# A change to a kernel

A Trainium2 kernel in raw Bass. Each change is traced through the code before it is run; then its result is given, and at the end why.

## The inputs

From the reference program:

~~~python
D_MODEL = 1024
BATCH = 1
SEQ = 1024
DEPTH = 1
DEC_BATCH = 8
DEC_SEQ = 1
PAST_LEN = 8192
PAGE_SIZE = 128
MIX_WIDTH = D_MODEL
SSM_WIDTH = MIX_WIDTH // 2
CONV_WIDTH = MIX_WIDTH - SSM_WIDTH
SSM_GROUP = 16
N_SSM_GROUPS = SSM_WIDTH // SSM_GROUP
SSM_STATE = 64
CONV_K = 3
CONV_HEADS = 8
D_FF = 2816
IN_PROJ_WIDTH = SSM_WIDTH + 3 * CONV_WIDTH
EPS = 1e-6
DT_MIN = 1e-3
DT_MAX = 1e-1
kernel_name = "hymba_s5_shortconv_macaron_step"
~~~

The reference program's inputs, by name, type and shape:

~~~text
x_prompt: float32 [1, 1024, 1024]
x_sample: float32 [8, 1, 1024]
state_ssm_re: float32 [1, 8, 32, 64]
state_ssm_im: float32 [1, 8, 32, 64]
state_conv: float32 [1, 8, 2, 512]
ffn1_norm: float32 [1, 1024]
ffn1_w_gate: float32 [1, 1024, 2816]
ffn1_w_up: float32 [1, 1024, 2816]
ffn1_w_down: float32 [1, 2816, 1024]
mix_norm: float32 [1, 1024]
w_in: float32 [1, 1024, 2048]
ssm_lambda_re: float32 [1, 32, 64]
ssm_lambda_im: float32 [1, 32, 64]
ssm_log_dt: float32 [1, 32]
ssm_b_re: float32 [1, 32, 64, 16]
ssm_b_im: float32 [1, 32, 64, 16]
ssm_c_re: float32 [1, 32, 16, 64]
ssm_c_im: float32 [1, 32, 16, 64]
ssm_d: float32 [1, 512]
ssm_w_glu: float32 [1, 512, 512]
ssm_b_glu: float32 [1, 512]
conv_w: float32 [1, 3, 512]
w_out: float32 [1, 1024, 1024]
ffn2_norm: float32 [1, 1024]
ffn2_w_gate: float32 [1, 1024, 2816]
ffn2_w_up: float32 [1, 1024, 2816]
ffn2_w_down: float32 [1, 2816, 1024]
final_norm: float32 [1024]
~~~

## The kernel

This version passes the check below. Parts that the changes do not touch are left out, as marked.

~~~python
from contextlib import ExitStack
import numpy as np
import concourse.bass as bass
from concourse import mybir
F32 = mybir.dt.float32
F32R = mybir.dt.float32r
ALU = mybir.AluOpType
ACT = mybir.ActivationFunctionType
P = 128
D = 1024
DC = D // P
SEQ = 1024
DEC = 8
S8 = 8
NK = SEQ // S8
NT = SEQ + DEC
TB = 3
TW = NT // TB
QW = TW // 4
XN = TB * DC
FF = 2816
NF = FF // P
W = 512
WC = W // P
# ... lines 25 to 31 left out
YC = DEC + NK
# ... lines 33 to 37 left out
class Unit:
    def __init__(self, slot, before):
        self.slot, self.before = slot, before
    def full(self, bank):
        return 3 * self.before + bank + 1
    def at(self, step):
# ... lines 44 to 62 stand in the diff
    add("buffer", 1)
# ... lines 64 to 71 left out
    for j in range(4):
        add(("y", j), j % 2)
    add("states", 0)
# ... lines 75 to 87 stand in the diff
WEIGHTED += [("glu", j) for j in range(WC)]
# ... lines 89 to 94 stand in the diff
def hybrid_trunk(nc, a, o):
    ctx = ExitStack()
    def sb(name, shape, dt=F32, stack=ctx):
        return stack.enter_context(nc.sbuf_tensor(name, shape, dt))
    def sem(name):
        return ctx.enter_context(nc.semaphore(name))
    def dram(name, shape):
        return nc.dram_tensor(name, shape, F32, kind="Internal").ap()
    with ctx:
        HT = sb("HT", [P, DC, NT])
        RAW = sb("RAW", [P, 3, D])
        WH = sb("WH", [P, 3, D], F32R)
        WL = sb("WL", [P, 3, D], F32R)
        IDENT = sb("IDENT", [P, P])
        ONES = sb("ONES", [P, P])
# ... lines 110 to 112 left out
        EPSC = sb("EPSC", [P, 1])
# ... lines 114 to 119 left out
        RQ = sb("RQ", [QW, 2 * TB, 4])
# ... lines 121 to 131 left out
        HH = sb("HH", [P, 2, NT], F32R)
        HL = sb("HL", [P, 2, NT], F32R)
# ... lines 134 to 139 left out
        R = sb("R", [P, NT])
# ... lines 141 to 157 left out
        XH = sb("XH", [P, DC, NT], F32R)
        XL = sb("XL", [P, DC, NT], F32R)
# ... lines 160 to 186 left out
        AB = [[ctx.enter_context(nc.psum_tensor(f"bank{s}{b}", [P, 512], F32)) for b in range(3)] for s in range(2)]
        DB = [ctx.enter_context(nc.psum_tensor(f"bank_down{b}", [P, 512], F32)) for b in range(2)]
        UD = dram("u_scratch", [W, NT])
# ... lines 190 to 192 left out
        banks_full = [sem("banks_full_0"), sem("banks_full_1")]
        banks_free = [sem("banks_free_0"), sem("banks_free_1")]
        raw_full = [sem(f"raw_full_{s}") for s in range(3)]
        w_hi = [sem(f"w_hi_{s}") for s in range(3)]
        w_split = [sem(f"w_split_{s}") for s in range(3)]
# ... lines 198 to 202 left out
        x_in = [sem(f"x_in_{s}") for s in range(S8 + 1)]
# ... lines 204 to 209 left out
        xt_free = sem("xt_free")
# ... lines 211 to 217 stand in the diff
        sums_done = sem("sums_done")
        rt_done = sem("rt_done")
# ... lines 220 to 225 stand in the diff
        b_in = sem("b_in")
# ... lines 227 to 259 left out
        def cols(tb):
# ... lines 261 to 267 stand in the diff
        x_rows = a["x_prompt"].rearrange("b (k s) d -> (b k) s d", s=S8)
        xs_rows = a["x_sample"].rearrange("b t d -> (b t) d")
        w_in = a["w_in"][0]
        def columns(w, n, k=DC):
            return w.rearrange("(c p) m -> p c m", p=P)[:, 0:k, n * P:(n + 1) * P] if isinstance(n, int) \
                else w.rearrange("(c p) m -> p c m", p=P)[:, 0:k, bass.ds(n * P, P)]
        def weights_of(name):
            what, j = name
            if what == "glu":
                return columns(a["ssm_w_glu"][0], j, WC)
            first = {"u": 0, "xc": W, "gb": 2 * W, "gc": 3 * W}[what] // P
            return columns(w_in, first + j)
        def down_rows(w, f):
            return w[f * P:(f + 1) * P, :] if isinstance(f, int) else w[bass.ds(f * P, P), :]
        @block.sync
        def _(sp):
# ... lines 284 to 296 stand in the diff
            for s in range(2, S8):
                sp.dma_start(X[:, s, :], x_rows[:, s, :]).then_inc(x_in[s], 16)
            sp.dma_start(XD[:, :], xs_rows).then_inc(x_in[S8], 16)
            load(1, 0, columns(a["ffn1_w_up"][0], 0))
# ... lines 301 to 314 stand in the diff
            def store_u(j):
                unit = UNITS[("u", j)]
                sp.wait_ge(banks_free[unit.slot], unit.full(2))
# ... lines 318 to 336 left out
            ug = UD.rearrange("(g c) n -> c g n", c=C16)
# ... lines 338 to 368 left out
            sp.wait_ge(banks_full[unit.slot], unit.full(2))
# ... lines 370 to 378 left out
            sp.dma_start(o["conv_prompt"][0, 0], VO[DEC:DEC + 2, :]).then_inc(small_out, 16)
# ... lines 380 to 388 stand in the diff
            sp.dma_start(GF[:, :], a["final_norm"].rearrange("(o d) -> o d", o=1).to_broadcast([P, D])).then_inc(gf_in, 16)
            y_rows = o["y_prompt"].rearrange("b (k s) d -> (b k) s d", s=S8)
            for s in range(S8 + 1):
# ... lines 392 to 399 left out
        def _(pe):
            def product3(out, wh, wl, xh, xl, first, last):
                pe.matmul(out, wh, xh, start=first, stop=False)
                pe.matmul(out, wh, xl, start=False, stop=False)
                return pe.matmul(out, wl, xh, start=False, stop=last)
            def bank_wait(unit, b):
                if isinstance(unit.before, int) and unit.before == 0:
# ... lines 407 to 412 stand in the diff
                else:
# ... lines 414 to 429 stand in the diff
                    if x_wait is not None:
                        pe.wait_ge(*x_wait[tb])
                    bank_wait(unit, tb)
                    if down is not None:
                        pe.wait_ge(h_ready, 3 * down[0] + tb + 1)
# ... lines 435 to 486 stand in the diff
                    step(i * 2 + 1, 0)
                    step(i * 2 + 2, 1)
                step(NF - 1, 0)
            pe.wait_ge(const_done, 3)
            def x_transpose(s):
                pe.wait_ge(x_in[s], 16)
                for h in range(2):
                    if s > 0:
                        pe.wait_ge(xt_free, 2 * s + h - 1)
                    for c in range(4 * h, 4 * h + 4):
# ... lines 497 to 499 left out
                        else:
# ... lines 501 to 512 stand in the diff
                for s in spreads:
                    x_spread(s)
            def parameters():
                pe.wait_ge(par_set, 3)
                pe.wait_ge(xt_free, 2 * (S8 + 1))
# ... lines 518 to 527 left out
            x_next((3,), (2,))
# ... lines 529 to 537 stand in the diff
                bank_wait(unit, b)
# ... lines 539 to 541 left out
                last.then_inc(banks_full[unit.slot], 1)
            for n in range(8, 12):
                unit, b = UNITS[("tab", n // 3)], n % 3
                bank_wait(unit, b)
# ... lines 546 to 604 left out
            last.then_inc(banks_full[unit.slot], 3)
# ... lines 606 to 610 left out
            for j in range(WC):
                project(UNITS[("glu", j)], WEIGHTS[("glu", j)], ZH, ZL, WC, x_wait=zw if j == 0 else None)
                if j >= 1:
# ... lines 614 to 620 stand in the diff
            for tb in range(TB):
                down_block(d, d % 2, tb)
            for s in range(S8 + 1):
                unit = UNITS[("out", s)]
                bank_wait(unit, 2)
                last_col = (s + 1) * NK if s < S8 else NT
                pe.wait_ge(down_free, TILES * d + DC * -(-last_col // TW))
# ... lines 628 to 631 left out
                last.then_inc(banks_full[unit.slot], 3)
        @block.scalar
        def _(act):
# ... lines 635 to 641 stand in the diff
            def h_hi(d, par, tb, wait):
# ... lines 643 to 645 left out
                act.activation(HH[:, par, cols(tb)], T[:, cols(tb)], ACT.Copy).then_inc(hi_done, 1)
            def upper(k, i):
# ... lines 648 to 654 stand in the diff
                        act.wait_ge(down_free, TILES * d + DC * tb + c + 1)
                        if i >= 3:
                            block, q = divmod(i - 3, DC)
                            act.wait_ge(acc_done, (DC - 1) * (TB * (k - 1) + block) + max(q, 1))
                        act.activation(SQ[:, (i % 3) * TW:(i % 3 + 1) * TW], HT[:, c, cols(tb)], ACT.Square
                                       ).then_inc(sq_done, 1)
# ... lines 661 to 672 stand in the diff
                squares(0, 0, DC)
                squares(1, 0, 5)
# ... lines 675 to 704 stand in the diff
                        h_hi(f + down, par, tb, (banks_free[1], uu.at(f).full(tb)))
                def step(f, par):
                    split_hi(1, f + wu, unit=uu.at(f - 1))
                    if isinstance(f, int) and f == 1:
# ... lines 709 to 719 stand in the diff
# ... lines 720 to 730 left out
# ... lines 731 to 741 stand in the diff
# ... lines 742 to 744 left out
                act.activation(JUNK[0:m, :], src, ACT.Square, accum_out=SS[0:m, s, 0:1]).then_inc(sq_x, 1)
                act.wait_ge(sq_x, s + 1)
# ... lines 747 to 756 stand in the diff
            split_hi(0, 0)
            for s in range(2, 5):
                x_rms(s)
                x_spread(s - 1)
            for i in range(DC):
                upper(0, i)
            x_rms(5)
# ... lines 764 to 770 left out
            for s in range(6, S8 + 1):
                x_spread(s)
# ... lines 773 to 804 stand in the diff
                act.wait_ge(banks_full[unit.slot], unit.full(b))
                take(act, unit, b)
                if n < 8:
                    act.activation(WT[:, 2 * n:2 * n + 2, :, :].rearrange("p g r n -> p (g r n)"), AB[unit.slot][b][:, :],
                                   ACT.Copy).then_inc(banks_free[unit.slot], 1)
                else:
                    if n == 8:
                        act.wait_ge(disc_p, 5)
                    src = AB[unit.slot][b][0:32, :].rearrange("p (g n) -> p g n", n=P)
# ... lines 814 to 828 left out
            for c in range(WC):
# ... lines 830 to 842 left out
                if c == 0:
                    for n, items in enumerate(V_BANKS):
# ... lines 845 to 847 left out
                        src = AB[vu.slot][b][:, 0:len(items) * YC].rearrange("p (q n) -> p q n", n=YC)
# ... lines 849 to 887 left out
            for j in range(WC):
                unit = UNITS[("glu", j)]
                for tb in range(TB):
                    act.wait_ge(banks_full[unit.slot], unit.full(tb))
# ... lines 892 to 894 left out
                    act.activation(S[:, cols(tb)], AB[unit.slot][tb][:, 0:TW], ACT.Sigmoid, bias=BG[:, j:j + 1]
                                   ).then_inc(banks_free[unit.slot], 1)
                for tb in range(TB):
# ... lines 898 to 911 stand in the diff
                m = NK if s < S8 else DEC
                act.wait_ge(banks_full[unit.slot], unit.full(2))
# ... lines 914 to 922 left out
        def _(dve):
            def f(t):
                return t.bitcast(F32)
            def split_lo(slot, n, k=DC):
                dve.wait_ge(w_hi[slot], n + 1)
                dve.tensor_tensor(WL[:, slot, 0:k * P], RAW[:, slot, 0:k * P], f(WH[:, slot, 0:k * P]), ALU.subtract
                                  ).then_inc(w_split[slot], 1)
            def h_lo(d, par, tb):
                dve.wait_ge(hi_done, 3 * d + tb + 1)
                dve.tensor_tensor(HL[:, par, cols(tb)], T[:, cols(tb)], f(HH[:, par, cols(tb)]), ALU.subtract
                                  ).then_inc(h_ready, 1)
# ... lines 934 to 941 left out
            def add_block(d, tb, scale=0.5):
                for j in range(DC):
                    add_tile(d, tb, j, scale)
# ... lines 945 to 954 stand in the diff
                    dve.reciprocal(RQ[:, n, :], RQ[:, n, :]).then_inc(rcp_done, 1)
                    dve.wait_ge(rcp_done, n + 1)
                    for q in range(4):
                        at = tb * TW + q * QW
                        dve.tensor_scalar(R[0:QW, at:at + QW], IDENT[0:QW, 0:QW], RQ[:, n, q:q + 1], None, ALU.mult
                                          ).then_inc(diag_done, 1)
                for tb in range(TB):
                    for j in range(DC):
                        add_tile(d, tb, j, scale)
                        if tb > 0 and j == 5:
# ... lines 965 to 978 stand in the diff
                    dve.wait_ge(banks_full[1], uu.at(n).full(tb))
                    dve.wait_ge(banks_free[0], ug.at(n).full(tb))
# ... lines 981 to 987 stand in the diff
                    split_lo(1, n + wu)
                    split_lo(2, n + (down - 1))
                    for tb in range(TB):
                        add_block(n + (down - 1), tb)
                        mul(n, tb)
                        if tb == 0:
# ... lines 994 to 1001 stand in the diff
# ... lines 1002 to 1012 left out
                split_lo(1, n + wu)
                split_lo(2, n + down - 1)
# ... lines 1015 to 1025 stand in the diff
                    last = dve.tensor_copy(LRI[:, n, :], DB[0][:, 32 * n:32 * n + GP])
# ... lines 1027 to 1029 left out
                for ri in range(2):
                    dve.wait_ge(par_full, 2 + ri)
                    for g2 in range(2):
                        half = slice(g2 * NS, (g2 + 1) * NS)
                        src = DB[1 - ri][half, :].rearrange("p (g e c) -> p g e c", e=2, c=C16)[:, :, g2, :]
                        dve.tensor_scalar(CA[half, :, ri, 0:C16], src, (1.0, -1.0)[ri], None, ALU.mult).then_inc(c_done, 1)
# ... lines 1036 to 1038 left out
            def x_tile(s):
# ... lines 1040 to 1047 left out
                dve.tensor_scalar(R[0:m, s * P:s * P + m], IDENT[0:m, 0:m], RS[0:m, s:s + 1], None, ALU.mult
                                  ).then_inc(diag_x, 1)
# ... lines 1050 to 1060 stand in the diff
            for s in range(2, 5):
                x_tile(s)
            x_scaled(0, 2)
            x_tile(5)
            x_tile(6)
            x_scaled(1, 5)
            x_tile(7)
# ... lines 1068 to 1078 stand in the diff
                    split_lo(2, DOWNC)
            unit = UNITS[("tab", 3)]
            dve.wait_ge(banks_free[unit.slot], unit.full(2))
# ... lines 1082 to 1152 left out
            for j in range(WC):
                unit = UNITS[("glu", j)]
                for tb in range(TB):
                    dve.wait_ge(banks_free[unit.slot], unit.full(tb))
                    dve.wait_ge(h_ready, 3 * (DOWNS + j - 1) + tb + 1)
# ... lines 1158 to 1161 left out
                if j < 2:
                    next_lo(("glu", j + 2))
# ... lines 1164 to 1176 stand in the diff
            for s in range(S8 + 1):
# ... lines 1178 to 1181 left out
                dve.tensor_tensor(SS[0:m, s, 0:1], SS[0:m, s, 0:1], SS[0:m, s, 1:2], ALU.add).then_inc(ss_sum, 1)
# ... lines 1183 to 1194 left out
        def _(pool):
# ... lines 1196 to 1203 left out
            pool.memset(ONES[:, :], 1.0).then_inc(const_done, 1)
            pool.memset(EPSC[:, :], EPS).then_inc(const_done, 1)
# ... lines 1206 to 1212 left out
                           ).then_inc(par_in, 16)
# ... lines 1214 to 1224 stand in the diff
                        i, n = DC * tb + c, TB * (k - 1) + tb
                        pool.wait_ge(sq_done, XN * (k - 1) + i + 1)
                        square = lambda j: SQ[:, (j % 3) * TW:(j % 3 + 1) * TW]
                        if c == 1:
                            ins = pool.tensor_tensor(R[:, cols(tb)], square(i - 1), square(i), ALU.add)
                        else:
                            pool.wait_ge(acc_done, (DC - 1) * n + c - 1)
                            ins = pool.tensor_tensor(R[:, cols(tb)], R[:, cols(tb)], square(i), ALU.add)
                        ins.then_inc(acc_done, 1)
                lower(k, 0, XN)
# ... lines 1235 to 1238 left out
            for ri, name in enumerate(("ssm_c_re", "ssm_c_im")):
                src = a[name][0].rearrange("(q g) c p -> (g c) q p", q=4)
# ... lines 1241 to 1415 left out
    for name, shape in _OUTS:
# ... lines 1417 to 1420 left out
~~~

## The check

Each version is built for the chip and then run in the instruction-level simulator with its race detector on. The run must end, and the outputs must be finite and agree with the reference within bounds. A version can fail by a data race, a semaphore race, a deadlock, NaN or inf, wrong values, a read of memory that it has not written, or a refusal by the build. The simulator fills memory that was never written with NaN and refuses most reads of bytes that still belong to an earlier tile.

## Change 1, to the kernel above

~~~diff
--- before.py
+++ after.py
@@ -44,19 +44,22 @@
         return Unit(self.slot, self.before + step)
 def plan():
     units, used, weights, loaded = {}, [0, 0], {}, [0, 0, 0]
-    def add(name, slot, weighted=False, times=1):
+    def weigh(name, slot, times=1):
+        weights[name] = (slot, loaded[slot])
+        loaded[slot] += times
+    def add(name, slot, weighted=False, times=1, weights_in=None):
         units[name] = Unit(slot, used[slot])
         used[slot] += times
         if weighted:
-            weights[name] = loaded[slot]
-            loaded[slot] += times
-    for n in range(3):
-        add(("rms", n), 1)
+            weigh(name, slot if weights_in is None else weights_in, times)
     add("gate1", 0, True, NF)
     add("up1", 1, True, NF)
-    add("norm2", 1)
-    for j in range(WC):
-        add(("u", j), j % 2, True)
+    weigh("down1", 2, NF - 1)
+    weigh("last1", 0)
+    for j, slot in enumerate((2, 1, 0, 1)):
+        add(("u", j), j % 2, True, weights_in=slot)
+    weigh("downc", 2, WC)
+    weigh("downs", 2, WC - 1)
     for n in range(4):
         add(("tab", n), n % 2)
     add("carried", 0)
@@ -75,13 +78,21 @@
     add("vout", 1)
     for j in range(WC):
         add(("glu", j), j % 2, True)
-    add("norm3", 1)
+    weigh("last_s", 1)
+    weigh("up2_first", 2)
+    weigh("down2", 2, NF - 1)
     add("gate2", 0, True, NF)
-    add("up2", 1, True, NF)
+    add("up2", 1)
+    weigh("up2_rest", 1, NF - 1)
+    used[1] += NF - 1
+    weigh("last2", 0)
     for s in range(S8 + 1):
         add(("out", s), s % 2)
     return units, weights
 UNITS, WEIGHTS = plan()
+FIRST_UP = {"1": WEIGHTS["up1"], "2": WEIGHTS["up2_first"]}
+UP = {"1": WEIGHTS["up1"][1], "2": WEIGHTS["up2_rest"][1] - 1}
+GATE = {"1": WEIGHTS["gate1"][1], "2": WEIGHTS["gate2"][1]}
 WEIGHTED = [("u", j) for j in range(WC)]
 for _c in range(WC):
     WEIGHTED += [("xc", _c), ("gc", _c), ("gb", _c)]
@@ -89,6 +100,9 @@
 DOWN1, DOWNC, DOWNS, DOWN2 = 0, NF, NF + WC, NF + 2 * WC
 ND = 2 * NF + 2 * WC
 TILES = TB * DC
+def down_weights(d):
+    special = {NF - 1: "last1", DOWNS + WC - 1: "last_s", ND - 1: "last2"}
+    return WEIGHTS[special[d]] if isinstance(d, int) and d in special else (2, d)
 V_ITEMS = 2 * GP
 V_BANKS = [list(range(b, min(b + 3, V_ITEMS))) for b in range(0, V_ITEMS, 3)]
 Y_BANKS = [[0, 1, 2], [3, 4, 5], [6, 7]]
@@ -211,7 +225,7 @@
         par_full = sem("par_full")
         par_free = sem("par_free")
         xn_hi = sem("xn_hi")
-        xn_ready = sem("xn_ready")
+        xn_low = [sem("xn_low_pool"), sem("xn_low_dve")]
         xn_tmp = sem("xn_tmp")
         sq_done = sem("sq_done")
         acc_done = sem("acc_done")
@@ -220,6 +234,8 @@
         rcp_done = sem("rcp_done")
         diag_done = sem("diag_done")
         const_done = sem("const_done")
+        spread_full = sem("spread_full")
+        spread_free = sem("spread_free")
         gain_in = sem("gain_in")
         consts_in = sem("consts_in")
         c_in = sem("c_in")
@@ -261,7 +277,22 @@
             return slice(tb * TW, (tb + 1) * TW)
         def ring(i):
             return (S, T)[i % 6 // 3][:, (i % 3) * TW:(i % 3 + 1) * TW]
+        def x_bank(s):
+            if s < 6:
+                return AB[1][1 + s % 2], s - 2 if s >= 2 else None
+            return AB[1][2], s - 1
+        def by_dve(i):
+            return i % 3 == 2
+        def low_count(k, i):
+            if by_dve(i):
+                return xn_low[1], XN // 3 * k + (i + 1) // 3
+            return xn_low[0], XN // 3 * 2 * k + (i + 1) - (i + 1) // 3
+        def wait_xn(eng, k):
+            eng.wait_ge(*low_count(k, XN - 2))
+            eng.wait_ge(*low_count(k, XN - 1))
         def take(eng, unit, bank=0):
+            if isinstance(unit.before, int) and 3 * unit.before + bank == 0:
+                return
             eng.wait_ge(banks_free[unit.slot], 3 * unit.before + bank)
         def last_tile(d):
             return TILES * (d + 1)
@@ -284,13 +315,12 @@
             def load(slot, n, src):
                 if not (isinstance(n, int) and n == 0):
                     sp.wait_ge(w_split[slot], n)
-                k = src.shape[1] if slot < 2 else DC
-                dst = RAW[:, slot, 0:k * P]
-                if slot < 2:
-                    dst = dst.rearrange("p (c m) -> p c m", m=P)
+                dst = RAW[:, slot, :]
+                if len(src.shape) == 3:
+                    dst = dst.rearrange("p (c m) -> p c m", m=P)[:, 0:src.shape[1]]
                 sp.dma_start(dst, src).then_inc(raw_full[slot], 16)
             def load_named(name):
-                load(UNITS[name].slot, WEIGHTS[name], weights_of(name))
+                load(*WEIGHTS[name], weights_of(name))
             for s in range(2):
                 sp.dma_start(X[:, s, :], x_rows[:, s, :]).then_inc(x_in[s], 16)
             load(0, 0, columns(a["ffn1_w_gate"][0], 0))
@@ -301,14 +331,18 @@
             sp.dma_start(o["conv_sample"][0, :, 0, :], a["state_conv"][0, :, 1, :]).then_inc(small_out, 16)
             load(2, 0, down_rows(a["ffn1_w_down"][0], 0))
             def ffn_rest(which, wg, wu, wd, down):
-                with sp.Fori(1, NF) as f:
-                    load(0, f + WEIGHTS["gate" + which], columns(wg, f))
-                    load(1, f + WEIGHTS["up" + which], columns(wu, f))
+                with sp.Fori(1, NF - 1) as f:
+                    load(0, f + GATE[which], columns(wg, f))
+                    load(1, f + UP[which], columns(wu, f))
                     load(2, f + down, down_rows(wd, f))
+                f = NF - 1
+                load(0, f + GATE[which], columns(wg, f))
+                load(1, f + UP[which], columns(wu, f))
+                load(*WEIGHTS["last" + which], down_rows(wd, f))
             ffn_rest("1", a["ffn1_w_gate"][0], a["ffn1_w_up"][0], a["ffn1_w_down"][0], DOWN1)
             for j in range(2):
                 load_named(("u", j))
-            sp.wait_ge(xn_ready, 2 * XN)
+            wait_xn(sp, 1)
             for ri, name in enumerate(("state_ssm_re", "state_ssm_im")):
                 sp.dma_start(CARR[:, ri, :], a[name][0].rearrange("b (g e) p -> (b g) (e p)", e=2)).then_inc(carr_in, 16)
             sp.dma_start(CBUF[:, :], a["state_conv"][0].rearrange("b r c -> (b r) c")).then_inc(carr_in, 16)
@@ -380,9 +414,9 @@
             for j in range(2, WC):
                 load_named(("glu", j))
                 load(2, DOWNS + j - 1, down_rows(a["w_out"][0], j - 1))
-            load(0, WEIGHTS["gate2"], columns(a["ffn2_w_gate"][0], 0))
-            load(2, DOWNS + 3, down_rows(a["w_out"][0], 3))
-            load(1, WEIGHTS["up2"], columns(a["ffn2_w_up"][0], 0))
+            load(*WEIGHTS["gate2"], columns(a["ffn2_w_gate"][0], 0))
+            load(*WEIGHTS["last_s"], down_rows(a["w_out"][0], 3))
+            load(*WEIGHTS["up2_first"], columns(a["ffn2_w_up"][0], 0))
             load(2, DOWN2, down_rows(a["ffn2_w_down"][0], 0))
             ffn_rest("2", a["ffn2_w_gate"][0], a["ffn2_w_up"][0], a["ffn2_w_down"][0], DOWN2)
             sp.wait_ge(small_out, 16 * 7)
@@ -407,6 +441,7 @@
                     return
                 pe.wait_ge(banks_free[unit.slot], 3 * unit.before + b - 2)
             def down_tile(d, par, tb, j):
+                slot = down_weights(d)[0]
                 tile = TILES * d + DC * tb + j
                 if isinstance(d, int) and d == 0 and tb == 0 and j < 2:
                     pe.wait_ge(par_free, 3)
@@ -414,16 +449,18 @@
                     pe.wait_ge(down_free, tile - 1)
                 out = DB[(DC * tb + j) % 2][:, 0:TW]
                 m = slice(j * P, (j + 1) * P)
-                product3(out, WH[:, 2, m], WL[:, 2, m], HH[:, par, cols(tb)], HL[:, par, cols(tb)], True, True
+                product3(out, WH[:, slot, m], WL[:, slot, m], HH[:, par, cols(tb)], HL[:, par, cols(tb)], True, True
                          ).then_inc(down_full, 1)
             def down_start(d):
-                pe.wait_ge(w_split[2], d + 1)
+                slot, n = down_weights(d)
+                pe.wait_ge(w_split[slot], n + 1)
             def down_block(d, par, tb):
                 pe.wait_ge(h_ready, 3 * d + tb + 1)
                 for j in range(DC):
                     down_tile(d, par, tb, j)
-            def project(unit, weight, xh=XH, xl=XL, k=DC, x_wait=None, xn=None, down=None, after={}):
-                pe.wait_ge(w_split[unit.slot], weight + 1)
+            def project(unit, weight, xh=XH, xl=XL, k=DC, x_wait=None, down=None):
+                slot, number = weight
+                pe.wait_ge(w_split[slot], number + 1)
                 if down is not None:
                     down_start(down[0])
                 for tb in range(TB):
@@ -435,52 +472,65 @@
                     out = AB[unit.slot][tb][:, 0:TW]
                     for c in range(k):
                         m = slice(c * P, (c + 1) * P)
-                        if xn is not None:
-                            pe.wait_ge(xn_ready, XN * xn + DC * tb + c + 1)
-                        last = product3(out, WH[:, unit.slot, m], WL[:, unit.slot, m], xh[:, c, cols(tb)],
+                        last = product3(out, WH[:, slot, m], WL[:, slot, m], xh[:, c, cols(tb)],
                                         xl[:, c, cols(tb)], c == 0, c == k - 1)
                         if c == k - 1:
                             last.then_inc(banks_full[unit.slot], 1)
                         if down is not None:
                             down_tile(down[0], down[1], tb, c)
-                        if (tb, c) in after:
-                            after[tb, c]()
-            def norm_sums(unit, k, tb):
-                bank_wait(unit, tb)
+            def project_two(units, weights, k, after):
+                for slot, number in weights:
+                    pe.wait_ge(w_split[slot], number + 1)
+                for tb in range(TB):
+                    for unit in units:
+                        bank_wait(unit, tb)
+                    for group in (((0, 1),) if tb < TB - 1 else ((0,), (1,))):
+                        for c in range(DC):
+                            m = slice(c * P, (c + 1) * P)
+                            if group[0] == 0:
+                                pe.wait_ge(*low_count(k, DC * tb + c))
+                            for n in group:
+                                slot = weights[n][0]
+                                last = product3(AB[units[n].slot][tb][:, 0:TW], WH[:, slot, m], WL[:, slot, m],
+                                                XH[:, c, cols(tb)], XL[:, c, cols(tb)], c == 0, c == DC - 1)
+                                if c == DC - 1:
+                                    last.then_inc(banks_full[units[n].slot], 1)
+                            if (tb, c) in after:
+                                after[tb, c]()
+            def norm_sums(free, k, tb):
+                pe.wait_ge(banks_free[free.slot], free.full(tb))
                 pe.wait_ge(acc_done, (DC - 1) * (TB * (k - 1) + tb + 1))
                 for q in range(4):
                     at = tb * TW + q * QW
-                    last = pe.matmul(AB[unit.slot][tb][0:QW, TW + q:TW + q + 1], R[:, at:at + QW], ONES[:, 0:1],
+                    last = pe.matmul(AB[1][tb][0:QW, TW + q:TW + q + 1], R[:, at:at + QW], ONES[:, 0:1],
                                      start=True, stop=True)
                 last.then_inc(sums_done, 1)
-            def norm_spread(unit, k, tb):
+            def norm_spread(k, tb):
                 for q in range(4):
                     at = tb * TW + q * QW
                     pe.wait_ge(diag_done, 4 * (TB * (k - 1) + tb) + q + 1)
-                    last = pe.matmul(AB[unit.slot][tb][:, q * QW:(q + 1) * QW], ONES[0:QW, :], R[0:QW, at:at + QW],
+                    last = pe.matmul(AB[1][tb][:, q * QW:(q + 1) * QW], ONES[0:QW, :], R[0:QW, at:at + QW],
                                      start=True, stop=True)
-                last.then_inc(banks_full[unit.slot], 1)
-            def last_down(d, unit, k):
+                last.then_inc(spread_full, 1)
+            def last_down(d, free, k):
                 down_start(d)
                 for tb in range(TB):
                     pe.wait_ge(h_ready, 3 * d + tb + 1)
                     for j in range(DC):
                         down_tile(d, d % 2, tb, j)
                         if tb > 0 and j == 4:
-                            norm_sums(unit, k, tb - 1)
+                            norm_sums(free, k, tb - 1)
                         if tb > 0 and j == DC - 1:
-                            norm_spread(unit, k, tb - 1)
-                return {(0, 3): lambda: norm_sums(unit, k, TB - 1), (1, 0): lambda: norm_spread(unit, k, TB - 1)}
-            def ffn(which, down, xn, after, between):
+                            norm_spread(k, tb - 1)
+                return {(0, 3): lambda: norm_sums(free, k, TB - 1), (1, 0): lambda: norm_spread(k, TB - 1)}
+            def ffn(which, down, k, after, between):
                 ug, uu = UNITS["gate" + which], UNITS["up" + which]
-                wg, wu = WEIGHTS["gate" + which], WEIGHTS["up" + which]
-                project(ug, wg, xn=xn, after=after)
-                project(uu, wu)
+                project_two((ug, uu), (WEIGHTS["gate" + which], FIRST_UP[which]), k, after)
                 if between is not None:
                     between()
                 def step(f, par):
-                    project(ug.at(f), f + wg)
-                    project(uu.at(f), f + wu, down=(f + (down - 1), par))
+                    project(ug.at(f), (0, f + GATE[which]))
+                    project(uu.at(f), (1, f + UP[which]), down=(f + (down - 1), par))
                 step(1, 0)
                 step(2, 1)
                 with pe.Fori(1, (NF - 2) // 2) as i:
@@ -501,12 +551,13 @@
                             last = pe.transpose(DB[h][:, (c % 4) * DEC:(c % 4 + 1) * DEC], XD[:, m], IDENT[0:DEC, 0:DEC])
                     last.then_inc(xt_full, 1)
             def x_spread(s):
-                unit, b = UNITS[("rms", s // 3)], s % 3
                 m = P if s < S8 else DEC
-                bank_wait(unit, b)
+                bank, earlier = x_bank(s)
+                if earlier is not None:
+                    pe.wait_ge(spread_free, earlier + 1)
                 pe.wait_ge(diag_x, s + 1)
-                pe.matmul(AB[unit.slot][b][:, 0:m], ONES[0:m, :], R[0:m, s * P:s * P + m], start=True, stop=True
-                          ).then_inc(banks_full[unit.slot], 1)
+                pe.matmul(bank[:, 0:m], ONES[0:m, :], R[0:m, s * P:s * P + m], start=True, stop=True
+                          ).then_inc(spread_full, 1)
             def x_next(transposes, spreads):
                 for s in transposes:
                     x_transpose(s)
@@ -529,9 +580,10 @@
             x_next((4,), (3,))
             ffn("1", DOWN1, 0, {(0, DC - 1): lambda: x_next((5, 6), (4, 5)), (1, DC - 1): lambda: x_next((7, 8), (6, 7, 8))},
                 parameters)
-            after = last_down(DOWN1 + NF - 1, UNITS["norm2"], 1)
-            for j in range(WC):
-                project(UNITS[("u", j)], WEIGHTS[("u", j)], xn=1 if j == 0 else None, after=after if j == 0 else {})
+            after = last_down(DOWN1 + NF - 1, UNITS["up1"].at(NF - 1), 1)
+            project_two((UNITS[("u", 0)], UNITS[("u", 1)]), (WEIGHTS[("u", 0)], WEIGHTS[("u", 1)]), 1, after)
+            for j in range(2, WC):
+                project(UNITS[("u", j)], WEIGHTS[("u", j)])
             pe.wait_ge(disc_p, 4)
             for n in range(8):
                 unit, b = UNITS[("tab", n // 3)], n % 3
@@ -614,7 +666,7 @@
                     down_start(DOWNS + j - 1)
                     for tb in range(TB):
                         down_block(DOWNS + j - 1, (j - 1) % 2, tb)
-            after = last_down(DOWNS + 3, UNITS["norm3"], 2)
+            after = last_down(DOWNS + 3, UNITS[("glu", 3)], 2)
             ffn("2", DOWN2, 2, after, None)
             d = DOWN2 + NF - 1
             down_start(d)
@@ -635,7 +687,7 @@
             def split_hi(slot, n, k=DC, unit=None, down=None):
                 act.wait_ge(raw_full[slot], (n + 1) * 16)
                 if unit is not None:
-                    act.wait_ge(banks_full[slot], unit.full(2))
+                    act.wait_ge(banks_full[unit.slot], unit.full(2))
                 if down is not None:
                     act.wait_ge(down_full, last_tile(down))
                 act.activation(WH[:, slot, 0:k * P], RAW[:, slot, 0:k * P], ACT.Copy).then_inc(w_hi[slot], 1)
@@ -648,7 +700,10 @@
                 tb, c = divmod(i, DC)
                 act.wait_ge(xn_tmp, XN * k + i + 1)
                 act.activation(XH[:, c, cols(tb)], ring(i), ACT.Copy).then_inc(xn_hi, 1)
-            def norm(unit, k, d, free_unit):
+            def spread(n, columns, src):
+                act.wait_ge(spread_full, n + 1)
+                act.activation(R[:, columns], src, ACT.Copy).then_inc(spread_free, 1)
+            def norm(k, d, free_unit):
                 def squares(tb, first, last):
                     for c in range(first, last):
                         i = DC * tb + c
@@ -661,12 +716,10 @@
                 def root(tb):
                     n = TB * (k - 1) + tb
                     act.wait_ge(sums_done, n + 1)
-                    act.activation(RQ[:, n, :], AB[unit.slot][tb][0:QW, TW:TW + 4], ACT.Sqrt, bias=EPSC[0:QW, :],
+                    act.activation(RQ[:, n, :], AB[1][tb][0:QW, TW:TW + 4], ACT.Sqrt, bias=EPSC[0:QW, :],
                                    scale=1.0 / D).then_inc(rt_done, 1)
-                def spread(tb):
-                    act.wait_ge(banks_full[unit.slot], unit.full(tb))
-                    take(act, unit, tb)
-                    act.activation(R[:, cols(tb)], AB[unit.slot][tb][:, 0:TW], ACT.Copy).then_inc(banks_free[unit.slot], 1)
+                def spread_block(tb):
+                    spread(S8 + 1 + TB * (k - 1) + tb, cols(tb), AB[1][tb][:, 0:TW])
                 def uppers(first, last):
                     for i in range(first, last):
                         upper(k, i)
@@ -675,30 +728,29 @@
                 root(0)
                 squares(1, 5, DC)
                 squares(2, 0, 1)
-                spread(0)
+                spread_block(0)
                 squares(2, 1, 5)
                 root(1)
                 squares(2, 5, DC)
-                spread(1)
+                spread_block(1)
                 for u in free_unit:
                     act.wait_ge(banks_full[u.slot], u.full(2))
                 uppers(0, 6)
                 root(2)
                 uppers(6, DC + 3)
-                spread(2)
+                spread_block(2)
                 uppers(DC + 3, XN)
-            def ffn(which, down, last_next):
+            def ffn(which, down):
                 ug, uu = UNITS["gate" + which], UNITS["up" + which]
-                wg, wu = WEIGHTS["gate" + which], WEIGHTS["up" + which]
-                def silu(f, d):
-                    if isinstance(f, int) and f == 0:
-                        take(act, ug)
-                    for tb in range(TB):
+                wg, wu = GATE[which], UP[which]
+                def silu(f, blocks=range(TB)):
+                    for tb in blocks:
                         act.wait_ge(banks_full[0], ug.at(f).full(tb))
                         if not (isinstance(f, int) and f == 0):
                             act.wait_ge(banks_free[1], uu.at(f - 1).full(tb))
                         else:
-                            act.wait_ge(xn_ready, XN if down == 0 else 3 * XN)
+                            take(act, ug, tb)
+                            wait_xn(act, 0 if down == 0 else 2)
                         act.activation(S[:, cols(tb)], AB[0][tb][:, 0:TW], ACT.Silu).then_inc(banks_free[0], 1)
                 def uppers(f, par):
                     for tb in range(TB):
@@ -709,11 +761,12 @@
                         split_hi(2, down) if down == 0 else split_hi(2, down, down=down - 1)
                     else:
                         split_hi(2, f + (down - 1), down=f + (down - 2))
-                    silu(f, f + down)
+                    silu(f)
                     split_hi(0, f + (wg + 1), unit=ug.at(f))
                     uppers(f, par)
-                silu(0, down)
+                silu(0, (0, 1))
                 split_hi(0, wg + 1, unit=ug)
+                silu(0, (2,))
                 uppers(0, 0)
                 if down == 0:
                     act.wait_ge(lri_done, 3)
@@ -731,11 +784,9 @@
                 f = NF - 1
                 split_hi(1, f + wu, unit=uu.at(f - 1))
                 split_hi(2, f + (down - 1), down=f + (down - 2))
-                silu(f, f + down)
-                if last_next is not None:
-                    split_hi(0, last_next, unit=ug.at(f))
+                silu(f)
+                split_hi(0, WEIGHTS["last" + which][1], unit=ug.at(f))
                 uppers(f, 1)
-                split_hi(2, f + down, down=f + down - 1)
             act.wait_ge(const_done, 3)
             def x_rms(s):
                 src, m = (X[:, s, :], P) if s < S8 else (XD[:, :], DEC)
@@ -747,10 +798,8 @@
                 act.activation(RS[0:m, s:s + 1], SS[0:m, s, 0:1], ACT.Sqrt, bias=EPSC[0:m, :], scale=1.0 / D
                                ).then_inc(sqrt_x, 1)
             def x_spread(s):
-                unit, b = UNITS[("rms", s // 3)], s % 3
                 m = P if s < S8 else DEC
-                act.wait_ge(banks_full[unit.slot], unit.full(b))
-                act.activation(R[:, s * P:s * P + m], AB[unit.slot][b][:, 0:m], ACT.Copy).then_inc(banks_free[unit.slot], 1)
+                spread(s, slice(s * P, s * P + m), x_bank(s)[0][:, 0:m])
             x_rms(0)
             x_rms(1)
             x_spread(0)
@@ -773,32 +822,35 @@
             for i in range(2 * DC, XN):
                 upper(0, i)
             split_hi(1, 0)
-            ffn("1", DOWN1, WEIGHTS[("u", 0)])
-            split_hi(1, WEIGHTS[("u", 1)], unit=UNITS["up1"].at(NF - 1))
+            ffn("1", DOWN1)
+            split_hi(*WEIGHTS[("u", 0)], down=DOWN1 + NF - 2)
+            split_hi(*WEIGHTS[("u", 1)], unit=UNITS["up1"].at(NF - 1))
             act.wait_ge(disc_p, 4)
-            norm(UNITS["norm2"], 1, NF - 1, [UNITS["gate1"].at(NF - 1), UNITS["up1"].at(NF - 1)])
+            norm(1, NF - 1, [UNITS["gate1"].at(NF - 1), UNITS["up1"].at(NF - 1)])
             def evict(unit, tb, dst):
                 act.wait_ge(banks_full[unit.slot], unit.full(tb))
                 take(act, unit, tb)
                 act.activation(dst[:, cols(tb)], AB[unit.slot][tb][:, 0:TW], ACT.Copy).then_inc(banks_free[unit.slot], 1)
             def next_split(name):
                 i = WEIGHTED.index(name)
-                slot = UNITS[name].slot
-                before = [w for w in WEIGHTED[:i] if UNITS[w].slot == slot]
+                slot, number = WEIGHTS[name]
+                before = [w for w in WEIGHTED[:i] if WEIGHTS[w][0] == slot]
                 k = WC if name[0] == "glu" else DC
-                split_hi(slot, WEIGHTS[name], k, unit=UNITS[before[-1]])
+                split_hi(slot, number, k, unit=UNITS[before[-1]])
             for j in range(WC):
                 unit = UNITS[("u", j)]
                 dst = (S, T)[j % 2]
                 if j >= 2:
                     act.wait_ge(u_out[j - 2], 16)
                 if j == 0:
-                    act.wait_ge(xn_ready, 2 * XN)
+                    split_hi(*WEIGHTS[("u", 2)], down=DOWN1 + NF - 1)
+                    wait_xn(act, 1)
                 for tb in range(TB):
                     evict(unit, tb, dst)
-                next_split(WEIGHTED[j + 2])
                 if j == 0:
-                    split_hi(2, DOWNC, down=DOWNC - 1)
+                    split_hi(2, DOWNC, unit=unit)
+                else:
+                    next_split(WEIGHTED[j + 2])
             act.wait_ge(down_full, last_tile(DOWN1 + NF - 1))
             for n in range(12):
                 unit, b = UNITS[("tab", n // 3)], n % 3
@@ -898,14 +950,14 @@
                     h_hi(DOWNS + j, j % 2, tb, (gate_done, 3 * j + tb + 1))
                 if j < 2:
                     next_split(("glu", j + 2))
+                if j == 3:
+                    split_hi(*WEIGHTS["last_s"], unit=UNITS[("glu", 3)])
                 if j >= 1:
                     split_hi(2, DOWNS + j, down=DOWNS + j - 1)
                 if j == 2:
-                    split_hi(0, WEIGHTS["gate2"], unit=UNITS[("glu", 2)])
-                if j == 3:
-                    split_hi(1, WEIGHTS["up2"], unit=UNITS[("glu", 3)])
-            norm(UNITS["norm3"], 2, DOWNS + 3, [UNITS[("glu", 3)]])
-            ffn("2", DOWN2, None)
+                    split_hi(*WEIGHTS["gate2"], unit=UNITS[("glu", 2)])
+            norm(2, DOWNS + 3, [UNITS[("glu", 3)]])
+            ffn("2", DOWN2)
             act.wait_ge(h_ready, 3 * ND)
             for s in range(S8 + 1):
                 unit = UNITS[("out", s)]
@@ -945,10 +997,21 @@
             def scaled(k, i):
                 tb, c = divmod(i, DC)
                 if i >= 6:
-                    dve.wait_ge(xn_ready, XN * k + i - 5)
+                    dve.wait_ge(*low_count(k, i - 6))
                 dve.scalar_tensor_tensor(ring(i), HT[:, c, cols(tb)], GAIN[:, k, c:c + 1], R[:, cols(tb)], ALU.mult,
                                          ALU.mult).then_inc(xn_tmp, 1)
-            def norm(unit, k, d, scale):
+            def lower(k, i):
+                tb, c = divmod(i, DC)
+                dve.wait_ge(xn_hi, XN * k + i + 1)
+                dve.tensor_tensor(XL[:, c, cols(tb)], ring(i), f(XH[:, c, cols(tb)]), ALU.subtract
+                                  ).then_inc(xn_low[1], 1)
+            def normalised(k, tb):
+                for i in range(DC * tb, DC * (tb + 1) + 2):
+                    if i < DC * (tb + 1):
+                        scaled(k, i)
+                    if i - 2 >= DC * tb and by_dve(i - 2):
+                        lower(k, i - 2)
+            def norm(k, d, scale):
                 def diagonals(tb):
                     n = TB * (k - 1) + tb
                     dve.wait_ge(rt_done, n + 1)
@@ -965,14 +1028,13 @@
                             diagonals(tb - 1)
                 dve.wait_ge(h_ready, 3 * d + 3)
                 for tb in range(TB):
-                    dve.wait_ge(banks_free[unit.slot], unit.full(tb))
-                    for c in range(DC):
-                        scaled(k, DC * tb + c)
+                    dve.wait_ge(spread_free, S8 + 1 + TB * (k - 1) + tb + 1)
+                    normalised(k, tb)
                     if tb == 0:
                         diagonals(2)
-            def ffn(which, down, last_next):
+            def ffn(which, down):
                 ug, uu = UNITS["gate" + which], UNITS["up" + which]
-                wg, wu = WEIGHTS["gate" + which], WEIGHTS["up" + which]
+                wg, wu = GATE[which], UP[which]
                 def mul(n, tb):
                     if isinstance(n, int) and n == 0:
                         take(dve, uu, tb)
@@ -981,7 +1043,7 @@
                     if not (isinstance(n, int) and n == 0):
                         dve.wait_ge(h_ready, 3 * (n + (down - 1)) + tb + 1)
                     else:
-                        dve.wait_ge(xn_ready, XN if down == 0 else 3 * XN)
+                        wait_xn(dve, 0 if down == 0 else 2)
                     dve.tensor_tensor(T[:, cols(tb)], AB[1][tb][:, 0:TW], S[:, cols(tb)], ALU.mult
                                       ).then_inc(banks_free[1], 1)
                 def step(n, par):
@@ -994,8 +1056,9 @@
                             split_lo(0, n + (wg + 1))
                     for tb in range(TB):
                         h_lo(n + down, par, tb)
-                split_lo(0, wg + 1)
-                for tb in range(TB):
+                for tb in range(TB):
+                    if tb == 2:
+                        split_lo(0, wg + 1)
                     mul(0, tb)
                 for tb in range(TB):
                     h_lo(down, 0, tb)
@@ -1015,11 +1078,11 @@
                 for tb in range(TB):
                     add_block(n + down - 1, tb)
                     mul(n, tb)
-                    if tb == 0 and last_next is not None:
-                        split_lo(0, last_next)
-                for tb in range(TB):
-                    h_lo(n + down, 1, tb)
-                split_lo(2, n + down)
+                    if tb == 0:
+                        split_lo(*WEIGHTS["last" + which])
+                    else:
+                        h_lo(n + down, 1, tb - 1)
+                h_lo(n + down, 1, TB - 1)
             def parameters():
                 dve.wait_ge(par_full, 1)
                 for n in range(3):
@@ -1050,11 +1113,9 @@
             def x_scaled(tb, last_tile):
                 if tb == 0:
                     dve.wait_ge(gain_in, 48)
-                unit = UNITS[("rms", last_tile // 3)]
-                dve.wait_ge(banks_free[unit.slot], unit.full(last_tile % 3))
+                dve.wait_ge(spread_free, last_tile + 1)
                 dve.wait_ge(xt_free, 2 * last_tile + 2)
-                for c in range(DC):
-                    scaled(0, DC * tb + c)
+                normalised(0, tb)
             x_tile(0)
             x_tile(1)
             split_lo(0, 0)
@@ -1068,11 +1129,12 @@
             x_tile(8)
             x_scaled(2, 8)
             split_lo(1, 0)
-            ffn("1", DOWN1, WEIGHTS[("u", 0)])
-            split_lo(1, WEIGHTS[("u", 1)])
-            norm(UNITS["norm2"], 1, DOWN1 + NF - 1, 0.5)
+            ffn("1", DOWN1)
+            split_lo(*WEIGHTS[("u", 0)])
+            split_lo(*WEIGHTS[("u", 1)])
+            norm(1, DOWN1 + NF - 1, 0.5)
             def next_lo(name):
-                split_lo(UNITS[name].slot, WEIGHTS[name], WC if name[0] == "glu" else DC)
+                split_lo(*WEIGHTS[name], WC if name[0] == "glu" else DC)
             for j in range(WC):
                 next_lo(WEIGHTED[j + 2])
                 if j == 0:
@@ -1164,13 +1226,13 @@
                 if j >= 1:
                     for tb in range(TB):
                         add_block(DOWNS + j - 1, tb, 1.0)
+                        if tb == 0 and j == 3:
+                            split_lo(*WEIGHTS["last_s"])
                     split_lo(2, DOWNS + j)
                 if j == 2:
-                    split_lo(0, WEIGHTS["gate2"])
-                if j == 3:
-                    split_lo(1, WEIGHTS["up2"])
-            norm(UNITS["norm3"], 2, DOWNS + 3, 1.0)
-            ffn("2", DOWN2, None)
+                    split_lo(*WEIGHTS["gate2"])
+            norm(2, DOWNS + 3, 1.0)
+            ffn("2", DOWN2)
             for tb in range(TB):
                 add_block(DOWN2 + NF - 1, tb)
             dve.wait_ge(gf_in, 16)
@@ -1214,11 +1276,13 @@
             pool.dma_start(TMP[64:64 + GP, 0, 0:2], a["ssm_log_dt"][0].rearrange("(g e) -> g e", e=2)).then_inc(dt_in, 16)
             def lower(k, first, last):
                 for i in range(first, last):
+                    if by_dve(i):
+                        continue
                     tb, c = divmod(i, DC)
                     pool.wait_ge(xn_hi, XN * k + i + 1)
                     pool.tensor_tensor(XL[:, c, cols(tb)], ring(i), XH[:, c, cols(tb)].bitcast(F32), ALU.subtract
-                                       ).then_inc(xn_ready, 1)
-                pool.wait_ge(xn_ready, XN * k + last)
+                                       ).then_inc(xn_low[0], 1)
+                pool.wait_ge(*low_count(k, last - 1 if not by_dve(last - 1) else last - 2))
             def norm(k):
                 for tb in range(TB):
                     for c in range(1, DC):
~~~

### Trace

1. The hunks, in order.
- `plan()`: weights become (slot, number) pairs. The "rms", "norm2" and "norm3" units go, and the last down weights and `up2_first` are rehoused.
- `down_weights(d)` picks the WH/WL slot per down index.
- Semaphores: `xn_ready` becomes `xn_low[0]` (pool) and `xn_low[1]` (vector). `spread_full` and `spread_free` are new.
- `x_bank`, `by_dve`, `low_count`, `wait_xn` and an early return in `take` are added.
- sync: `load` accepts 3-D sources on any slot, and the last FFN trip is peeled.
- tensor: `project` takes a pair. `project_two` interleaves gate and up. Norm sums and spreads use AB[1] banks.
- scalar and vector: splits are reordered, `spread` is shared, and a third of the `lower` work moves to vector. Pool skips those indices.

2. Weight numbers, with NF=22 and WC=4. Slot 0 has gate1 0..21, last1 22, u2 23. Slot 1 has up1 0..21, u1 22, u3 23. Slot 2 has down1 0..20, u0 21, downc 22..25, downs 26..28, up2_first 29, down2 30..50. The constants are DOWNC=22, DOWNS=26, DOWN2=30 and ND=52. `down_weights` maps 21, 29 and 51 to the special slots and everything else to (2, d), so the numbering agrees. UP["2"] is the first `up2_rest` number minus one, so f=1 gives the first rest weight.

3. Is WH slot 2 overwritten while up2_first is still being read? Scalar's step f=1 first issues `split_hi(1, f + wu, unit=uu.at(f - 1))`, which waits for `up2.full(2)` on banks_full[1]. Only then does it split down2 number 0. That earlier wait covers slot 2.

4. Are the `low_count` totals right? For k=0, i=22 is pool: 23 - 7 = 16. For i=23 on vector: 24 // 3 = 8. For k=1 the bases are 16 and 8. Each semaphore has one incrementing engine, and `wait_xn` uses i=22 and i=23, one of each. Ring reuse by `scaled(i)` waits for the lower of i-6. Where that lower is vector's own, it was issued earlier because the lag is two. These counts close.

5. Can the spreads collide with the first up1 projection in AB[1]? up1.before is now 0, so its first pass has no earlier unit to wait for. Tiles 0, 2, 4 use AB[1][1] and tiles 1, 3, 5, 6, 7, 8 use AB[1][2]. Block 1 needs `low_count(0, 8)`, produced after `x_scaled(1, 5)` waits `spread_free` 6. Block 2 needs `x_scaled(2, 8)`, which waits 9. Every scalar read of a spread bank precedes the overwrite.

6. Does `project_two` start in time for FFN 1? Its first lines are:
`for slot, number in weights: pe.wait_ge(w_split[slot], number + 1)`
The weights are `(WEIGHTS["gate1"], FIRST_UP["1"])`, which is (0, 0) and (1, 0). Tensor therefore waits for w_split[0] >= 1 and w_split[1] >= 1 before any matmul of the call and before any entry of `after`.

7. Who raises w_split[1] to 1? Only `split_lo(1, 0)` on vector. The vector sequence is `x_tile(0)`, `x_tile(1)`, `split_lo(0, 0)`, tiles 2 to 4, `x_scaled(0, 2)`, `x_tile(5)`, `x_tile(6)`, `x_scaled(1, 5)`, `x_tile(7)`, `x_tile(8)`, `x_scaled(2, 8)`, and then `split_lo(1, 0)`. It stands after `x_scaled(2, 8)`, which has `dve.wait_ge(spread_free, last_tile + 1)`, that is 9.

8. Who gives spread_free 9? Scalar's `spread(8, ...)` waits for spread_full >= 9. Tensor reaches spread_full 9 in `x_spread(8)`. Before the call, the printed start ends with `x_next((4,), (3,))`, so only spreads 0 to 3 can be issued. Spreads 4 and 5 are in `after[(0, 7)]`, and 6, 7, 8 are in `after[(1, 7)]`, both inside `project_two`. spread_full stands at 4 when tensor enters the call.

9. Could scalar supply it another way? `split_hi(1, 0)` on scalar comes after `for i in range(2 * DC, XN): upper(0, i)`. upper(0, 16) needs xn_tmp 17, so it needs vector's `x_scaled(2, 8)` as well. Even w_hi[1] >= 1 is unreachable first. The cycle is: tensor waits w_split[1] 1, vector must pass spread_free 9, scalar must see spread_full 9, and tensor has not issued it. In the old code the gate projection alone carried `after`, waiting only for slot 0; the up weight was waited for afterwards.

10. Does another user of `project_two` share this? For u0 and u1, both vector splits precede `norm(1, ...)`, so tensor is not held by its own callbacks. For FFN 2, up2_first is number 29 of slot 2, split at j=3 of the glu loop, and gate2 at j=2, both before `norm(2, ...)`. Those calls start.

11. Is the last1 split order sound? Scalar splits it after `silu(f)` and before `uppers(f, 1)`. Vector takes its low part after `mul(21, 0)`, and h_lo of block 0 follows `mul(21, 1)`. Nothing there waits for a later item. The early u2 split does precede the eviction of u0, and the sync lines between `store_u` and the u2 load are left out, so that place stays undecided.

12. Weighing: the slot numbers, low counts and bank reuse hold. The wait on w_split[1] at the head of the first `project_two` closes a cycle through vector and scalar on every schedule, in the prologue, before any output. The semaphores are monotone and no other increment exists, so the forecast is a hang.

Verdict before the run: it deadlocks (chance of passing: 3 in 100).

### Result

The version deadlocked.

~~~text
DeadlockException: Deadlock detected!
simulate(): machine quiescent with 28 timeline(s) still parked — deadlock:
  core 0 I-10222: parked on SemWait { wait: SyncWait { sync_type: semaphore, id: 136, ant_name: Some("xn_hi"), wait_mode: sem_ge_imm, wait_value: Some(10), wait_reg: None }, receive_overhead_ns: 35 }
  core 0 I-391: parked on SemWait { wait: SyncWait { sync_type: semaphore, id: 111, ant_name: Some("w_split_1"), wait_mode: sem_ge_imm, wait_value: Some(1), wait_reg: None }, receive_overhead_ns: 12 }
  core 0 I-6538: parked on SemWait { wait: SyncWait { sync_type: semaphore, id: 147, ant_name: Some("spread_full"), wait_mode: sem_ge_imm, wait_value: Some(5), wait_reg: None }, receive_overhead_ns: 8 }
[cut]
~~~

## Trying a fix

Steps 6 to 9 found it. The cut message shows `w_split_1` >= 1 from the head of `project_two` and `spread_full` >= 5 from scalar's `x_spread(4)`; `xn_hi` >= 10 follows. Both halves of up weight 0 must precede anything needing transpose 5 or spread 4.

~~~diff
--- before.py
+++ after.py
@@ -810,4 +810,5 @@
             for i in range(DC):
                 upper(0, i)
+            split_hi(1, 0)
             x_rms(5)
             x_rms(6)
@@ -822,5 +823,4 @@
             for i in range(2 * DC, XN):
                 upper(0, i)
-            split_hi(1, 0)
             ffn("1", DOWN1)
             split_hi(*WEIGHTS[("u", 0)], down=DOWN1 + NF - 2)
@@ -1123,4 +1123,5 @@
                 x_tile(s)
             x_scaled(0, 2)
+            split_lo(1, 0)
             x_tile(5)
             x_tile(6)
@@ -1129,5 +1130,4 @@
             x_tile(8)
             x_scaled(2, 8)
-            split_lo(1, 0)
             ffn("1", DOWN1)
             split_lo(*WEIGHTS[("u", 0)])
~~~

The high split now needs only the unguarded load of `RAW` slot 1 and uppers 0 to 7, which rest on spreads 0 to 2; the low split precedes `x_tile(5)`. Tensor can then enter with both weights and reach its callbacks. Counts are unchanged. The risks are a left-out alias of the slot 1 buffers, and the early u2 split, whose load may stand behind `store_u(0)` in left-out lines. Chance of passing: 70 in 100.

The patched version passed the check.

The run confirms that the cycle is gone, in the simulator; the patched version was not run on a chip. The patch cures the fault by order alone: all waits and the merged projections stay, and no part of the change is given up. The forecast's "needs only the unguarded load of `RAW` slot 1 and uppers 0 to 7" is false: scalar's program order also puts `x_spread(3)` first, which needs the spread of tile 3. Neither named risk, both guesses at left-out lines, showed up.

## Why change 1 failed

The rule is in the code: a wait must not precede, on its own engine, the only work that leads to its increment. The old code passed `after` to the gate projection, which waited on slot 0 only, and waited for the up weight afterwards; that order protected the late split. A chip executes the same semaphore waits and would hang too (not run). The Trainium skill's page on debugging hangs lists an unsatisfiable set of waits as a cause.

The trace in hindsight. The forecast of a hang was right, and steps 6 to 9 decided it. They follow the cycle to "must pass spread_free 9", a true requirement, but lower counts are already unmet before it, such as spread_free 6 in `x_scaled(1, 5)`. Whether vector parks there or earlier, in `x_tile(5)` or `x_tile(6)`, is not shown, since lines of `x_tile` are left out. Step 12 is false in "before any output": sync issues the `o["conv_sample"]` copy with no wait on the blocked engines. Step 8 leaned on partly left-out tensor lines. Step 11 left the early u2 split open because of left-out sync lines; the patched version keeps that split and ends, which settles it for the simulator.

To carry over. When a change moves a wait ahead of other work on the same engine, as the merge of two projections moved a weight wait ahead of the callbacks here, check that the wait can be met without that work, following it through every engine's program order.
